# A change to a kernel

A Trainium2 kernel in Tile for eight cores. Each change is traced through the code before it is run; then its result is given, and at the end why.

## The reference

~~~python
import jax, jax.numpy as jnp
from jax import lax
import numpy as np
D_MODEL = 1024
BATCH = 1
SEQ = 1024
DEPTH = 1
HEAD_DIM = 128
HEADS_PER_GROUP = 4
DILATION_GROUPS = ((128, 1), (512, 4), (2048, 16))
N_GROUPS = 3
ATT_WIDTH = HEADS_PER_GROUP * HEAD_DIM
QKV_WIDTH = N_GROUPS * ATT_WIDTH
BAND_BLOCK = 128
LRU_WIDTH = D_MODEL
LRU_BLOCKS = 16
LRU_BLOCK_DIM = LRU_WIDTH // LRU_BLOCKS
CONV_WIDTH = 4
LRU_C = 8.0
N_BRANCHES = 2
NORM_EPS = 1e-6
NEG_INF = -1e30
SPLIT_SIZES = (QKV_WIDTH, QKV_WIDTH, QKV_WIDTH, ATT_WIDTH, LRU_WIDTH, LRU_WIDTH, N_BRANCHES * D_MODEL)
IN_WIDTH = 3 * QKV_WIDTH + ATT_WIDTH + 2 * LRU_WIDTH + N_BRANCHES * D_MODEL
kernel_name = "hybrid_dilated_attn_rglru_block"
def rms_norm(x, gain):
    xf = x.astype(jnp.float32)
    y = xf * lax.rsqrt(jnp.mean(xf * xf, axis=-1, keepdims=True) + NORM_EPS)
    return (y * gain.astype(jnp.float32)).astype(x.dtype)
def dilated_window_group(q, k, v, window, dilation):
    B, S, H, Dh = q.shape
    span = window // dilation
    L = S // dilation
    n_blk = -(-L // BAND_BLOCK)
    Lp = n_blk * BAND_BLOCK
    def to_sub(t):
        t = t.astype(jnp.float32).reshape(B, L, dilation, H, Dh).transpose(0, 2, 1, 3, 4)
        return jnp.pad(t, ((0, 0), (0, 0), (0, Lp - L), (0, 0), (0, 0)))
    def band(t):
        t = jnp.pad(to_sub(t), ((0, 0), (0, 0), (BAND_BLOCK, 0), (0, 0), (0, 0)))
        t = t.reshape(B, dilation, n_blk + 1, BAND_BLOCK, H, Dh)
        return jnp.concatenate([t[:, :, :-1], t[:, :, 1:]], axis=3)
    qs = to_sub(q).reshape(B, dilation, n_blk, BAND_BLOCK, H, Dh)
    kb = band(k)
    vb = band(v)
    s = jnp.einsum('brnqhd,brnkhd->brnhqk', qs, kb) * (Dh ** -0.5)
    qi = jnp.arange(BAND_BLOCK)[:, None] + BAND_BLOCK
    ki = jnp.arange(2 * BAND_BLOCK)[None, :]
    dist = qi - ki
    key_pos = jnp.arange(n_blk)[:, None, None] * BAND_BLOCK + ki[None] - BAND_BLOCK
    valid = (dist >= 0) & (dist <= span) & (key_pos >= 0)
    s = jnp.where(valid[None, None, :, None], s, NEG_INF)
    m = jnp.max(s, axis=-1)
    p = jnp.exp(s - m[..., None])
    l = jnp.sum(p, axis=-1)
    m = jnp.swapaxes(m, -1, -2)
    l = jnp.swapaxes(l, -1, -2)
    o = jnp.einsum('brnhqk,brnkhd->brnqhd', p, vb) / l[..., None]
    def from_sub(t):
        t = t.reshape((B, dilation, Lp) + t.shape[4:])[:, :, :L]
        t = jnp.swapaxes(t, 1, 2)
        return t.reshape((B, S) + t.shape[3:])
    return from_sub(o), from_sub(m), from_sub(l)
def dilated_attention(q, k, v):
    B, S, _ = q.shape
    shp = (B, S, N_GROUPS, HEADS_PER_GROUP, HEAD_DIM)
    qg, kg, vg = q.reshape(shp), k.reshape(shp), v.reshape(shp)
    outs, maxes, dens = [], [], []
    for g, (window, dilation) in enumerate(DILATION_GROUPS):
        o, m, l = dilated_window_group(qg[:, :, g], kg[:, :, g], vg[:, :, g], window, dilation)
        outs.append(o)
        maxes.append(m)
        dens.append(l)
    o = jnp.stack(outs, 0)
    m = jnp.stack(maxes, 0)
    l = jnp.stack(dens, 0)
    wgt = l * jnp.exp(m - jnp.max(m, axis=0, keepdims=True))
    o = jnp.sum(wgt[..., None] * o, axis=0) / jnp.sum(wgt, axis=0)[..., None]
    return o.reshape(B, S, ATT_WIDTH).astype(q.dtype)
def causal_depthwise_conv(u, w, b):
    S = u.shape[1]
    up = jnp.pad(u, ((0, 0), (CONV_WIDTH - 1, 0), (0, 0)))
    y = b
    for j in range(CONV_WIDTH):
        y = y + up[:, CONV_WIDTH - 1 - j: CONV_WIDTH - 1 - j + S] * w[j]
    return y
def rg_lru(u, w_rg, b_rg, w_ig, b_ig, lru_lambda):
    B, S, _ = u.shape
    uf = u.astype(jnp.float32)
    ub = uf.reshape(B, S, LRU_BLOCKS, LRU_BLOCK_DIM)
    r = jax.nn.sigmoid(jnp.einsum('bshi,hij->bshj', ub, w_rg.astype(jnp.float32)).reshape(B, S, LRU_WIDTH) + b_rg.astype(jnp.float32))
    i = jax.nn.sigmoid(jnp.einsum('bshi,hij->bshj', ub, w_ig.astype(jnp.float32)).reshape(B, S, LRU_WIDTH) + b_ig.astype(jnp.float32))
    log_a = -LRU_C * r * jax.nn.softplus(-lru_lambda.astype(jnp.float32))
    a = jnp.exp(log_a)
    xin = jnp.sqrt(-jnp.expm1(2.0 * log_a)) * (i * uf)
    def combine(left, right):
        a1, b1 = left
        a2, b2 = right
        return a1 * a2, a2 * b1 + b2
    _, h = lax.associative_scan(combine, (a, xin), axis=1)
    return h.astype(u.dtype)
def hybrid_layer(x, c, w_mod, b_mod, g_pre, w_in, conv_w, conv_b, w_rg, b_rg, w_ig, b_ig,
                 lru_lambda, w_pa, w_pb, w_o, g_post):
    mod = jax.nn.silu(c) @ w_mod + b_mod
    shift, scale, gate = jnp.split(mod[:, None, :], 3, axis=-1)
    h = rms_norm(x, g_pre) * (1 + scale) + shift
    proj = h @ w_in
    split_at = [int(v) for v in np.cumsum(SPLIT_SIZES)[:-1]]
    q, k, v, g_att, u, g_lru, merge = jnp.split(proj, split_at, axis=-1)
    y_a = (dilated_attention(q, k, v) * jax.nn.silu(g_att)) @ w_pa
    u = causal_depthwise_conv(u, conv_w, conv_b)
    y_b = (rg_lru(u, w_rg, b_rg, w_ig, b_ig, lru_lambda) * jax.nn.silu(g_lru)) @ w_pb
    gate_a, gate_b = jnp.split(jax.nn.sigmoid(merge), N_BRANCHES, axis=-1)
    out = (gate_a * y_a + gate_b * y_b) @ w_o
    return x + gate * rms_norm(out, g_post)
def setup_float32(seed: int = 0) -> dict:
    key = jax.random.key(0)
    ks = jax.random.split(key, 20)
    f32 = jnp.float32
    nrm = lambda k, shape, s: jax.random.normal(k, shape, f32) * s
    u = jax.random.uniform(ks[13], (DEPTH, LRU_WIDTH), f32, 0.9, 0.999)
    a_base = u ** (1.0 / LRU_C)
    lru_lambda = jnp.log(a_base) - jnp.log1p(-a_base)
    return {
        "x": nrm(ks[0], (BATCH, SEQ, D_MODEL), 1.0),
        "c": nrm(ks[1], (BATCH, D_MODEL), 1.0),
        "w_mod": nrm(ks[2], (DEPTH, D_MODEL, 3 * D_MODEL), 0.5 * D_MODEL ** -0.5),
        "b_mod": nrm(ks[3], (DEPTH, 3 * D_MODEL), 0.01),
        "g_pre": 1.0 + nrm(ks[4], (DEPTH, D_MODEL), 0.05),
        "w_in": nrm(ks[5], (DEPTH, D_MODEL, IN_WIDTH), D_MODEL ** -0.5),
        "conv_w": nrm(ks[6], (DEPTH, CONV_WIDTH, LRU_WIDTH), CONV_WIDTH ** -0.5),
        "conv_b": nrm(ks[7], (DEPTH, LRU_WIDTH), 0.01),
        "w_rg": nrm(ks[8], (DEPTH, LRU_BLOCKS, LRU_BLOCK_DIM, LRU_BLOCK_DIM), LRU_BLOCK_DIM ** -0.5),
        "b_rg": nrm(ks[9], (DEPTH, LRU_WIDTH), 0.01),
        "w_ig": nrm(ks[10], (DEPTH, LRU_BLOCKS, LRU_BLOCK_DIM, LRU_BLOCK_DIM), LRU_BLOCK_DIM ** -0.5),
        "b_ig": nrm(ks[11], (DEPTH, LRU_WIDTH), 0.01),
        "lru_lambda": lru_lambda,
        "w_pa": nrm(ks[14], (DEPTH, ATT_WIDTH, D_MODEL), ATT_WIDTH ** -0.5),
        "w_pb": nrm(ks[15], (DEPTH, LRU_WIDTH, D_MODEL), LRU_WIDTH ** -0.5),
        "w_o": nrm(ks[16], (DEPTH, D_MODEL, D_MODEL), D_MODEL ** -0.5),
        "g_post": 1.0 + nrm(ks[17], (DEPTH, D_MODEL), 0.05),
    }
def reference_float32(x, c, w_mod, b_mod, g_pre, w_in, conv_w, conv_b, w_rg, b_rg, w_ig, b_ig,
              lru_lambda, w_pa, w_pb, w_o, g_post):
    for layer in range(DEPTH):
        x = hybrid_layer(x, c, w_mod[layer], b_mod[layer], g_pre[layer], w_in[layer],
                         conv_w[layer], conv_b[layer], w_rg[layer], b_rg[layer],
                         w_ig[layer], b_ig[layer], lru_lambda[layer], w_pa[layer],
                         w_pb[layer], w_o[layer], g_post[layer])
    return x
_drawn_inputs = setup_float32
def setup_float32(seed=0):
    import zlib
    import numpy as np
    out = dict(_drawn_inputs(seed))
    spreads = {}
    factors = {'b_mod': 4.248,
     'g_pre': 3.398,
     'conv_b': 6.839,
     'b_rg': 64.0,
     'b_ig': 58.432,
     'g_post': 4.083}
    for name, (base, spread) in spreads.items():
        noise = np.random.default_rng([zlib.crc32(name.encode()), seed]).standard_normal(out[name].shape)
        drawn = base * np.exp(spread * noise) if base else spread * noise
        out[name] = __import__('jax').numpy.asarray(drawn.astype(out[name].dtype))
    for name, factor in factors.items():
        out[name] = (out[name] * factor).astype(out[name].dtype)
    return out
def setup_inputs():
    return {k: jnp.asarray(v).astype(jnp.bfloat16) for k, v in setup_float32(0).items()}
def reference(**inputs):
    out = reference_float32(**{k: v.astype(jnp.float32) for k, v in inputs.items()})
    return jax.tree.map(lambda v: v.astype(jnp.bfloat16), out)
~~~

## The kernel

This version passes the check below.

~~~python
import concourse.bass as bass
from concourse.libnrt import PhysicalAddress, get_dma_mask_from_physical, logical_to_physical_core_id
from concourse import mybir
F32 = mybir.dt.float32
BF = mybir.dt.bfloat16
AF = mybir.ActivationFunctionType
ALU = mybir.AluOpType
AX = mybir.AxisListType
MESH = ("core_a", "core_b", "hbm")
GROUPS = [list(range(8))]
NEG = -1.0e30
EPS = 1e-6
SCALE = 128.0 ** -0.5
def input_shard_spec():
    return {
        "w_mod": (None, None, MESH),
        "b_mod": (None, MESH),
        "conv_w": (None, None, MESH),
        "conv_b": (None, MESH),
        "w_rg": (None, MESH, None, None),
        "w_ig": (None, MESH, None, None),
        "b_rg": (None, MESH),
        "b_ig": (None, MESH),
        "lru_lambda": (None, MESH),
    }
def kernel(tc, ins, outs):
    nc = tc.nc
    out = outs[0]
    x = ins["x"][0]
    w_in = ins["w_in"][0]
    w_mod = ins["w_mod"][0]
    from contextlib import ExitStack
    with ExitStack() as es:
        es.enter_context(nc.allow_low_precision(reason="bf16 activations"))
        es.enter_context(nc.allow_non_contiguous_dma(reason="weight column slices"))
        dpool = es.enter_context(tc.tile_pool(name="dpool", bufs=1, space=bass.MemoryType.DRAM))
        cst = es.enter_context(tc.sbuf_pool(name="cst", bufs=1))
        wp = es.enter_context(tc.sbuf_pool(name="wp", bufs=1))
        act = es.enter_context(tc.sbuf_pool(name="act", bufs=1))
        tmp = es.enter_context(tc.sbuf_pool(name="tmp", bufs=2))
        ps = es.enter_context(tc.psum_pool(name="ps", bufs=6))
        pacc = es.enter_context(tc.psum_pool(name="pacc", bufs=1))
        E = mybir.EngineType
        es.enter_context(tc.manual_schedule(engines={E.PE, E.Activation, E.DVE, E.Pool, E.SP}))
        def bank(name="mm"):
            return ps.tile([128, 512], F32, tag="bank", name=name)
        c_sb = cst.tile([128, 8], BF, name="c_sb")
        nc.sync.dma_start(out=c_sb[:], in_=ins["c"][0].rearrange("(p k) -> p k", k=8))
        wmod_sb = wp.tile([128, 8, 384], BF, name="wmod_sb", tag="wmod")
        nc.sync.dma_start(out=wmod_sb[:], in_=w_mod.rearrange("(p k) c -> p k c", k=8))
        bmod_sb = cst.tile([1, 384], BF, name="bmod_sb")
        gp8 = cst.tile([8, 128], BF, name="gp8")
        rank_sp = nc.sync.partition_id()
        head = rank_sp // 2
        par_sp = rank_sp % 2
        xv = x.rearrange("(t i two) d -> two t i d", i=128, two=2)
        x_sb = []
        for t in range(4):
            if t % 2 == 0:
                xp = act.tile([128, 2, 1024], BF, name=f"x_{t}", tag=f"x{t}")
            xt = xp[:, t % 2]
            nc.sync.dma_start(out=xt, in_=xv[bass.ds(par_sp, 1), t, :, :].rearrange("o i d -> (o i) d"))
            x_sb.append(xt)
            if t == 1:
                nc.sync.dma_start(out=bmod_sb[:], in_=ins["b_mod"][:, :])
                nc.sync.dma_start(out=gp8[:], in_=ins["g_pre"][0].rearrange("(k p) -> k p", p=128))
        wv = w_in.rearrange("(k p) c -> p k c", p=128)
        def load_cols(name, idx_expr, hold=False, tag=None):
            t = wp.tile([128, 8, 128], BF, name=name, tag=tag or name)
            if hold:
                nc.gpsimd.memset(t[0:1, 0, 0:1], 0.0)
            nc.sync.dma_start(out=t[:], in_=wv[:, :, bass.ds(idx_expr * 128, 128)])
            return t
        nc.scalar.preload_act_table_set("natural_log_exp_and_others")
        ident = cst.tile([128, 128], BF, name="ident")
        nc.gpsimd.memset(ident[:], 1.0)
        nc.gpsimd.affine_select(
            out=ident[:], in_=ident[:], compare_op=ALU.is_equal, fill=0.0, base=0, pattern=[[-1, 128]], channel_multiplier=1
        )
        identf = cst.tile([128, 128], F32, name="identf")
        nc.gpsimd.tensor_copy(identf[:], ident[:])
        ones_bf = cst.tile([128, 128], BF, name="ones_bf")
        nc.vector.memset(ones_bf[:], 1.0)
        zero = cst.tile([128, 384], BF, name="zero")
        nc.vector.memset(zero[:], 0.0)
        epst = cst.tile([128, 1], F32, name="epst")
        nc.vector.memset(epst[:], EPS)
        u_sb = act.tile([128, 1028], F32, name="u_sb")
        nc.vector.memset(u_sb[:, 0:4], 0.0)
        wgate = cst.tile([128, 2, 128], BF, name="wgate")
        nc.vector.memset(wgate[:], 0.0)
        gp24 = cst.tile([24, 128], BF, name="gp24")
        nc.vector.memset(gp24[:], 0.0)
        modall = cst.tile([24, 128], F32, name="modall")
        hT_oth = act.tile([128, 8, 512], BF, name="hT_oth", tag="hTo")
        kv_oth = act.tile([128, 1024], BF, name="kv_oth")
        gR = act.tile([128, 8, 256], BF, name="gR")
        lruR = act.tile([128, 8, 128], BF, name="lruR")
        attR = act.tile([128, 8, 64], BF, name="attR")
        es2 = es.enter_context(ExitStack())
        cc = es2.enter_context(
            tc.collective(
                replica_groups=GROUPS, sems=8,
                shared_outs=[modall[:], hT_oth[:], kv_oth[:], gR[:], lruR[:], attR[:]],
            )
        )
        se = cst.tile([128, 3, 8], F32, name="se")
        nc.scalar.activation(out=se[:, 0], in_=c_sb[:], func=AF.Exp, scale=-1.0)
        nc.vector.tensor_scalar(out=se[:, 1], in0=se[:, 0], scalar1=1e30, scalar2=1.0, op0=ALU.min, op1=ALU.add)
        nc.vector.reciprocal(out=se[:, 2], in_=se[:, 1])
        sc_bf = cst.tile([128, 8], BF, name="sc_bf")
        nc.vector.tensor_mul(out=sc_bf[:], in0=se[:, 2], in1=c_sb[:])
        warm = bank("warm")
        for i_ in range(12):
            nc.tensor.matmul(warm[:, 0:384], lhsT=ones_bf[:], rhs=zero[:], start=True, stop=True)
        pmod = bank("pmod")
        for k in range(8):
            nc.tensor.matmul(pmod[0:1, 0:384], lhsT=sc_bf[:, k : k + 1], rhs=wmod_sb[:, k], start=(k == 0), stop=(k == 7))
        for i_ in range(5):
            nc.tensor.matmul(warm[:, 0:384], lhsT=ones_bf[:], rhs=zero[:], start=True, stop=True)
        modrow = cst.tile([1, 384], F32, name="modrow")
        nc.vector.tensor_add(out=modrow[:], in0=pmod[0:1, 0:384], in1=bmod_sb[:])
        inc = cc.remote_dma_broadcast_einops(
            modall[:], modrow[:], remote_sem=cc.sems[0], repeat="R o (w f) -> S (R o w) f", sizes={"w": 3}
        )
        cc.wait_inc(cc.sems[0], inc, acquire=[modall[:]])
        w_q, w_k, w_v = {}, {}, {}
        w_k[0] = load_cols("wk0", head + 12, hold=True)
        w_v[0] = load_cols("wv0", head + 24)
        w_q[0] = load_cols("wq0", head)
        w_u = load_cols("wu", rank_sp + 40)
        lrows = cst.tile([8, 128], BF, name="lrows")
        nc.sync.dma_start(out=lrows[0:4, :], in_=ins["conv_w"][0])
        for i_, nm in enumerate(("conv_b", "b_rg", "b_ig", "lru_lambda")):
            nc.sync.dma_start(out=lrows[4 + i_ : 5 + i_, :], in_=ins[nm][:, :])
        ss = tmp.tile([128, 4], F32, name="ss")
        ssb = tmp.tile([128, 4], F32, name="ssb")
        ls = tmp.tile([128, 4], F32, name="ls")
        rs = tmp.tile([128, 4], F32, name="rs")
        def sumsq_act(t, lo, hi):
            junk = tmp.tile([128, 1024], BF, name="junk", tag="junk", bufs=2)
            nc.scalar.activation(out=junk[:, 0 : hi - lo], in_=x_sb[t][:, lo:hi], func=AF.Square, accum_out=ss[:, t : t + 1])
        def sumsq_dve(t, lo, hi):
            junk = tmp.tile([128, 512], BF, name="junkd", bufs=1)
            nc.vector.scalar_tensor_tensor(
                out=junk[:, 0 : hi - lo], in0=x_sb[t][:, lo:hi], scalar=1.0, in1=x_sb[t][:, lo:hi], op0=ALU.mult,
                op1=ALU.mult, accum_out=ssb[:, t : t + 1],
            )
        def rstd(lo, hi):
            nc.scalar.activation(out=ls[:, lo:hi], in_=ss[:, lo:hi], func=AF.Ln, scale=1.0 / 1024, bias=epst[:])
            nc.scalar.activation(out=rs[:, lo:hi], in_=ls[:, lo:hi], func=AF.Exp, scale=-0.5)
        sumsq_act(0, 0, 1024)
        sumsq_dve(1, 0, 512)
        sumsq_act(1, 512, 1024)
        nc.vector.tensor_add(out=ss[:, 1:2], in0=ss[:, 1:2], in1=ssb[:, 1:2])
        rstd(0, 2)
        sumsq_dve(2, 512, 1024)
        sumsq_act(2, 0, 512)
        pcol = bank("pcol")
        nc.tensor.matmul(pcol[:, 0:8], lhsT=gp8[:], rhs=ident[0:8, 0:8], start=True, stop=True)
        pmt = bank("pmt")
        nc.tensor.matmul(pmt[:, 0:24], lhsT=modall[:], rhs=identf[0:24, 0:24], start=True, stop=True)
        pmv = pmt[:, 0:24].rearrange("p (w r) -> p w r", w=3)
        for i_ in range(4):
            nc.tensor.matmul(warm[:, 0:384], lhsT=ones_bf[:], rhs=zero[:], start=True, stop=True)
        gcol = cst.tile([128, 8], F32, name="gcol")
        nc.vector.tensor_copy(gcol[:], pcol[:, 0:8])
        shift = cst.tile([128, 8], F32, name="shift")
        gs = cst.tile([128, 8], F32, name="gs")
        nc.vector.tensor_copy(shift[:], pmv[:, 0])
        nc.vector.scalar_tensor_tensor(out=gs[:], in0=pmv[:, 1], scalar=1.0, in1=gcol[:], op0=ALU.add, op1=ALU.mult)
        hT_own = act.tile([128, 8, 512], BF, name="hT_own", tag="hTw")
        diags = [tmp.tile([128, 128], BF, name="dg", bufs=4) for _ in range(4)]
        def diag(t, eng):
            eng.tensor_scalar(out=diags[t][:], in0=ident[:], scalar1=rs[:, t : t + 1], scalar2=None, op0=ALU.mult)
        def transposes(th):
            for k2 in range(4):
                pt = bank("pt")
                for k in (2 * k2, 2 * k2 + 1):
                    o = 256 * (k % 2)
                    for t in range(2):
                        nc.tensor.matmul(
                            pt[:, o + 128 * t : o + 128 * t + 128], lhsT=x_sb[2 * th + t][:, 128 * k : 128 * k + 128],
                            rhs=diags[2 * th + t][:], start=True, stop=True,
                        )
                if th == 0 and k2 == 2:
                    diag(3, nc.vector)
                for k in (2 * k2, 2 * k2 + 1):
                    o = 256 * (k % 2)
                    dst = hT_own[:, k, 256 * th : 256 * th + 256]
                    if k2 % 2 == 0:
                        nc.vector.tensor_scalar(
                            out=dst, in0=pt[:, o : o + 256], scalar1=gs[:, k : k + 1], scalar2=shift[:, k : k + 1],
                            op0=ALU.mult, op1=ALU.add,
                        )
                    else:
                        nc.scalar.activation(
                            out=dst, in_=pt[:, o : o + 256], func=AF.Identity, scale=gs[:, k : k + 1], bias=shift[:, k : k + 1]
                        )
        diag(0, nc.vector)
        diag(1, nc.vector)
        sumsq_dve(3, 512, 1024)
        sumsq_act(3, 0, 512)
        nc.vector.tensor_add(out=ss[:, 2:4], in0=ss[:, 2:4], in1=ssb[:, 2:4])
        rstd(2, 4)
        diag(2, nc.gpsimd)
        transposes(0)
        transposes(1)
        hTs = (hT_own, hT_oth)
        def proj(w, half, name):
            p = bank(name)
            for k in range(8):
                nc.tensor.matmul(p[:], lhsT=w[:, k], rhs=hTs[half][:, k], start=(k == 0), stop=(k == 7))
            return p
        def vproj(g, name):
            p = bank(name)
            for b in range(4):
                for k in range(8):
                    hk = hT_own[:, k]
                    l = hk[:, 128 * b : 128 * b + 128] if g == 0 else gorder(hk, 1)[:, b // 2, b % 2]
                    nc.tensor.matmul(p[:, 128 * b : 128 * b + 128], lhsT=l, rhs=w_v[g][:, k], start=(k == 0), stop=(k == 7))
            return p
        def gorder(ap, g):
            if g == 1:
                return ap.rearrange("p (b i s) -> p s b i", b=2, s=2)
            if g == 2:
                return ap.rearrange("p (l m e) -> p m e l", m=4, e=2)
            return ap
        def gshape(ap, g):
            if g == 1:
                return ap.rearrange("p (s b i) -> p s b i", b=2, s=2)
            if g == 2:
                return ap.rearrange("p (m e l) -> p m e l", m=4, e=2)
            return ap
        kv_own = act.tile([128, 1024], BF, name="kv_own")
        p = bank("pk0")
        pv = bank("pv0")
        for th in range(2):
            for k in range(8):
                nc.tensor.matmul(
                    p[:, 256 * th : 256 * th + 256], lhsT=w_k[0][:, k], rhs=hT_own[:, k, 256 * th : 256 * th + 256],
                    start=(k == 0), stop=(k == 7),
                )
            for b in range(2 * th, 2 * th + 2):
                for k in range(8):
                    nc.tensor.matmul(
                        pv[:, 128 * b : 128 * b + 128], lhsT=hT_own[:, k, 128 * b : 128 * b + 128], rhs=w_v[0][:, k],
                        start=(k == 0), stop=(k == 7),
                    )
        nc.vector.tensor_copy(kv_own[:, 0:512], p[:])
        nc.scalar.activation(out=kv_own[:, 512:1024], in_=pv[:], func=AF.Copy)
        for arm in tc.SwitchCoreId([mybir.EngineType.Pool], n=128):
            dst = PhysicalAddress.from_phys(logical_to_physical_core_id(arm.logical ^ 1, arm.node_id_4), node_id=arm.node_id_4)
            to = dict(pid=dst.pnc, routing_id=dst.rid, dma_engine_mask=get_dma_mask_from_physical(arm.pa.phys, dst.phys))
            for i_ in range(2):
                cc.remote_dma(hT_oth[:, 4 * i_ : 4 * i_ + 4], hT_own[:, 4 * i_ : 4 * i_ + 4], remote_sem=cc.sems[1], **to)
        cc.wait_inc(cc.sems[1], 32, acquire=[hT_oth[:]])
        w_q[1] = load_cols("wq1", head + 4, hold=True)
        w_k[1] = load_cols("wk1", head + 16)
        w_q[2] = load_cols("wq2", head + 8)
        w_k[2] = load_cols("wk2", head + 20)
        for n_, nm in enumerate(("w_rg", "w_ig")):
            for b_ in range(2):
                nc.sync.dma_start(
                    out=wgate[64 * b_ : 64 * b_ + 64, n_, 64 * b_ : 64 * b_ + 64], in_=ins[nm][0, b_]
                )
        for arm in tc.SwitchCoreId([mybir.EngineType.Pool], n=128):
            dst = PhysicalAddress.from_phys(logical_to_physical_core_id(arm.logical ^ 1, arm.node_id_4), node_id=arm.node_id_4)
            to = dict(pid=dst.pnc, routing_id=dst.rid, dma_engine_mask=get_dma_mask_from_physical(arm.pa.phys, dst.phys))
            cc.remote_dma(kv_oth[:], kv_own[:], remote_sem=cc.sems[2], **to)
        cc.wait_inc(cc.sems[2], 16, acquire=[kv_oth[:]])
        w_v[1] = load_cols("wv1", head + 28, hold=True)
        w_v[2] = load_cols("wv2", head + 32)
        w_g = load_cols("wg", rank_sp + 48)
        w_ga = load_cols("wga", head + 36)
        w_m = wp.tile([128, 8, 256], BF, name="wm")
        nc.sync.dma_start(out=w_m[:], in_=wv[:, :, bass.ds(rank_sp * 256 + 7168, 256)])
        wpb_sb = wp.tile([128, 8, 1024], BF, name="wpb_sb")
        nc.sync.dma_start(out=wpb_sb[:], in_=ins["w_pb"][0].rearrange("(k p) c -> p k c", p=128))
        wpa_sb = wp.tile([128, 4, 1024], BF, name="wpa_sb")
        nc.sync.dma_start(out=wpa_sb[:], in_=ins["w_pa"][0].rearrange("(k p) c -> p k c", p=128))
        nc.sync.dma_start(out=gp24[16:24, :], in_=ins["g_post"][0].rearrange("(k p) -> k p", p=128))
        wo_sb = wp.tile([128, 8, 1024], BF, name="wo_sb")
        nc.sync.dma_start(out=wo_sb[:], in_=ins["w_o"][0].rearrange("(k p) c -> p k c", p=128))
        xo_sb = cst.tile([128, 1024], BF, name="xo_sb")
        nc.sync.dma_start(
            out=xo_sb[:], in_=x.rearrange("(s p) d -> s p d", p=128)[bass.ds(rank_sp, 1), :, :].rearrange("o p d -> (o p) d")
        )
        rank = nc.partition_id()
        par = rank % 2
        oth = 1 - par
        def sel(t, base, step, cm, n=128, src=None):
            nc.gpsimd.affine_select(
                out=t, in_=t if src is None else src, compare_op=ALU.is_ge, fill=NEG, base=base,
                pattern=step if isinstance(step, list) else [[step, n]], channel_multiplier=cm,
            )
        mB = cst.tile([128, 5, 128], BF, name="mB")
        sel(mB[:, 0], 0, 1, -1, src=zero[:, :128])
        sel(mB[:, 0], 64, -1, 1)
        sel(mB[:, 1], -64, -1, 1, src=zero[:, :128])
        sel(mB[:, 2], 0, 1, -1, src=zero[:, :128])
        sel(mB[:, 3], 0, -1, 1, src=zero[:, :128])
        sel(mB[:, 4], 0, 1, -1, src=zero[:, :128])
        sel(mB[:, 4, 64:128], -64, [[0, 64]], 1)
        mBo2 = cst.tile([128, 2, 2, 128], BF, name="mBo2")
        for v in range(2):
            sel(mBo2[:, v, 0], -(1 - v), 1, -1, src=zero[:, :128])
            sel(mBo2[:, v, 0], 64 - v, -1, 1)
            sel(mBo2[:, v, 1], -(64 + v), -1, 1, src=zero[:, :128])
        mBo = cst.tile([128, 2, 128], BF, name="mBo")
        nc.gpsimd.tensor_copy(mBo[:].unsqueeze(1), mBo2[:, bass.ds(par, 1)])
        mA0 = cst.tile([128, 2, 192], BF, name="mA0")
        mAo2 = cst.tile([128, 2, 192], BF, name="mAo2")
        sel(mA0[:, 0], 0, 1, -1, 192, src=zero[:, :192])
        sel(mA0[:, 0], 64, -1, 1, 192)
        for v in range(2):
            sel(mAo2[:, v], -v, 1, -1, 192, src=zero[:, :192])
            sel(mAo2[:, v], 63 + v, -1, 1, 192)
        nc.gpsimd.tensor_copy(mA0[:, 1:2], mAo2[:, bass.ds(par, 1)])
        mA0f = cst.tile([128, 2, 128], BF, name="mA0f")
        nc.gpsimd.tensor_copy(mA0f[:], mA0[:, :, 64:192])
        mA1 = cst.tile([128, 384], BF, name="mA1")
        sel(mA1[:, 0:128], 0, -1, 1, src=zero[:, :128])
        sel(mA1[:, 128:256], 0, 1, -1, src=zero[:, :128])
        sel(mA1[:, 256:384], 0, -1, 1, src=zero[:, :128])
        mA2 = cst.tile([128, 128], BF, name="mA2")
        sel(mA2[:], 0, -1, 1, src=zero[:, :128])
        sel(mA2[:, 0:64], 63, [[0, 64]], -1)
        qT, kT = {}, {}
        qT[0] = act.tile([128, 512], BF, name="qT0")
        p = proj(w_q[0], 0, "pq0")
        nc.scalar.activation(out=qT[0][:], in_=p[:], func=AF.Copy)
        plc = bank("plc")
        nc.tensor.matmul(plc[:, 0:8], lhsT=lrows[:], rhs=ident[0:8, 0:8], start=True, stop=True)
        lcol = cst.tile([128, 8], F32, name="lcol")
        nc.vector.tensor_copy(lcol[:], plc[:, 0:8])
        hb = cst.tile([128, 2], F32, name="hb")
        nc.vector.tensor_scalar(out=hb[:], in0=lcol[:, 5:7], scalar1=0.5, scalar2=None, op0=ALU.mult)
        spt = cst.tile([128, 6], F32, name="spt")
        lam = lcol[:, 7:8]
        nc.vector.tensor_scalar(out=spt[:, 0:1], in0=lam, scalar1=-1.0, scalar2=0.0, op0=ALU.mult, op1=ALU.max)
        nc.scalar.activation(out=spt[:, 1:2], in_=lam, func=AF.Abs)
        nc.scalar.activation(out=spt[:, 2:3], in_=spt[:, 1:2], func=AF.Exp, scale=-1.0)
        nc.scalar.activation(out=spt[:, 3:4], in_=spt[:, 2:3], func=AF.Ln, bias=1.0)
        nc.vector.tensor_add(out=spt[:, 4:5], in0=spt[:, 0:1], in1=spt[:, 3:4])
        zc = cst.tile([128, 4], F32, name="zc")
        for i_, m_ in enumerate((4.0, -4.0, -8.0)):
            nc.vector.tensor_scalar(out=zc[:, i_ : i_ + 1], in0=spt[:, 4:5], scalar1=m_, scalar2=None, op0=ALU.mult)
        nc.scalar.preload_act_table_set("exp_and_others")
        uview = u_sb[:, 4:1028].rearrange("p (j two) -> p two j", two=2)
        for half in range(2):
            p = proj(w_u, half, "pu")
            nc.scalar.activation(
                out=uview[:, bass.ds(par if half == 0 else oth, 1), :], in_=p[:].unsqueeze(1), func=AF.Copy
            )
        uc = act.tile([128, 1024], F32, name="uc")
        nc.vector.tensor_scalar(
            out=uc[:], in0=u_sb[:, 4:1028], scalar1=lcol[:, 0:1], scalar2=lcol[:, 4:5], op0=ALU.mult, op1=ALU.add
        )
        for j in range(1, 4):
            nc.vector.scalar_tensor_tensor(
                out=uc[:], in0=u_sb[:, 4 - j : 1028 - j], scalar=lcol[:, j : j + 1], in1=uc[:], op0=ALU.mult, op1=ALU.add
            )
        uc_bf = act.tile([128, 1024], BF, name="uc_bf")
        nc.gpsimd.tensor_copy(uc_bf[:], uc[:])
        kT[0] = (kv_own[:, 0:512], kv_oth[:, 0:512])
        mt = act.tile([128, 12], F32, name="mt")
        def masked_max(col, scores, mask, w):
            jk = tmp.tile([128, 384], F32, name="jk")
            nc.vector.tensor_tensor_reduce(
                out=jk[:, 0:w], in0=scores, in1=mask, scale=-1.0, scalar=3.0e38, op0=ALU.add, op1=ALU.min,
                accum_out=mt[:, col : col + 1],
            )
        for g in (1, 2):
            qT[g] = act.tile([128, 512], BF, name=f"qT{g}")
            p = proj(w_q[g], 0, f"pq{g}")
            nc.scalar.activation(out=gshape(qT[g][:], g), in_=gorder(p[:], g), func=AF.Copy)
            kT[g] = act.tile([128, 512], BF, name=f"kT{g}")
            p = proj(w_k[g], 0, f"pk{g}")
            nc.scalar.activation(out=gshape(kT[g][:], g), in_=gorder(p[:], g), func=AF.Copy)
            if g == 1:
                for b in range(4):
                    pa = bank("pa0")
                    w = 192 if b else 128
                    for e in range(2):
                        lo = 128 * b + 128 - w
                        nc.tensor.matmul(
                            pa[:, e * w : e * w + w], lhsT=qT[0][:, 128 * b : 128 * b + 128], rhs=kT[0][e][:, lo : lo + w],
                            start=True, stop=True,
                        )
                    if b:
                        masked_max(b, pa[:, 0:384], mA0[:].rearrange("p e c -> p (e c)"), 384)
                    else:
                        masked_max(0, pa[:, 0:256], mA0f[:].rearrange("p e c -> p (e c)"), 256)
        tr = act.tile([128, 1024], F32, name="tr", tag="tr")
        ti = act.tile([128, 1024], F32, name="ti")
        for n_, t_ in enumerate((tr, ti)):
            for hh in range(2):
                p = bank("pri")
                nc.tensor.matmul(p[:], lhsT=wgate[:, n_], rhs=uc_bf[:, 512 * hh : 512 * hh + 512], start=True, stop=True)
                nc.scalar.activation(
                    out=t_[:, 512 * hh : 512 * hh + 512], in_=p[:], func=AF.Tanh, scale=0.5, bias=hb[:, n_ : n_ + 1]
                )
        av = act.tile([128, 1024], F32, name="av", tag="x0")
        a2 = act.tile([128, 1024], F32, name="a2", tag="x2")
        nc.scalar.activation(out=av[:], in_=tr[:], func=AF.Exp, scale=zc[:, 1:2], bias=zc[:, 1:2])
        nc.scalar.activation(out=a2[:], in_=tr[:], func=AF.Exp, scale=zc[:, 2:3], bias=zc[:, 2:3])
        nc.scalar.activation(out=tr[:], in_=tr[:], func=AF.Tanh, scale=zc[:, 0:1], bias=zc[:, 0:1])
        for s in range(2):
            pa = bank("pa1")
            o = 256 * s
            nc.tensor.matmul(pa[:, 0:128], lhsT=qT[1][:, o : o + 128], rhs=kT[1][:, o : o + 128], start=True, stop=True)
            nc.tensor.matmul(pa[:, 128:384], lhsT=qT[1][:, o + 128 : o + 256], rhs=kT[1][:, o : o + 256], start=True, stop=True)
            masked_max(4 + 2 * s, pa[:, 0:128], mA1[:, 0:128], 128)
            masked_max(5 + 2 * s, pa[:, 128:384], mA1[:, 128:384], 256)
        pa = bank("pa2")
        for m in range(4):
            sl = slice(128 * m, 128 * m + 128)
            nc.tensor.matmul(pa[:, sl], lhsT=qT[2][:, sl], rhs=kT[2][:, sl], start=True, stop=True)
        for m in range(4):
            masked_max(8 + m, pa[:, 128 * m : 128 * m + 128], mA2[:], 128)
        mtb = act.tile([128, 12], BF, name="mtb")
        nc.vector.tensor_copy(mtb[:], mt[:])
        nc.vector.scalar_tensor_tensor(out=ti[:], in0=ti[:], scalar=1.0, in1=uc[:], op0=ALU.add, op1=ALU.mult)
        v_1 = act.tile([128, 4, 128], BF, name="v_1")
        p = vproj(1, "pv1")
        nc.scalar.activation(out=v_1[:].rearrange("p b c -> p (b c)"), in_=p[:], func=AF.Copy)
        pm = [bank("pm") for _ in range(3)]
        for g in range(3):
            for b in range(4):
                i_ = 4 * g + b
                if g == 0:
                    o = pm[0][:, 128 * b : 128 * b + 128]
                elif g == 1:
                    o = gorder(pm[1][:], 1)[:, b // 2, b % 2]
                else:
                    o = gorder(pm[2][:], 2)[:, b]
                nc.tensor.matmul(
                    o, lhsT=mtb[:, i_ : i_ + 1].broadcast_to([128, 128]),
                    rhs=ident[:] if g < 2 else ident[:].rearrange("p (e l) -> p e l", e=2), start=True, stop=True,
                )
        n1 = tmp.tile([128, 512], F32, name="n1", tag="t512", bufs=3)
        n0 = tmp.tile([128, 512], F32, name="n0", tag="t512", bufs=3)
        nc.vector.tensor_copy(n0[:], pm[0][:])
        nc.vector.tensor_tensor(out=n1[:], in0=pm[1][:], in1=n0[:], op=ALU.min)
        negM = act.tile([128, 512], BF, name="negM")
        nc.vector.tensor_tensor(out=negM[:], in0=pm[2][:], in1=n1[:], op=ALU.min)
        nc.vector.scalar_tensor_tensor(out=tr[:], in0=a2[:], scalar=1.0, in1=tr[:], op0=ALU.add, op1=ALU.mult)
        v_2 = act.tile([128, 4, 128], BF, name="v_2")
        PT = wp.tile([128, 24, 128], BF, name="PT", tag="wmod")
        v_own0 = kv_own[:, 512:1024].rearrange("p (b c) -> p b c", b=4)
        v_oth0 = kv_oth[:, 512:1024].rearrange("p (b c) -> p b c", b=4)
        k0, k1, k2 = kT[0], kT[1], kT[2]
        sets = [
            (mB[:, 0], 0, [(k0[0][:, 128 * b : 128 * b + 128], b, v_own0[:, b]) for b in range(4)]),
            (mBo[:, 0], 0, [(k0[1][:, 128 * b : 128 * b + 128], b, v_oth0[:, b]) for b in range(4)]),
            (mB[:, 1], 0, [(k0[0][:, 128 * b - 128 : 128 * b], b, v_own0[:, b - 1]) for b in range(1, 4)]),
            (mBo[:, 1], 0, [(k0[1][:, 128 * b - 128 : 128 * b], b, v_oth0[:, b - 1]) for b in range(1, 4)]),
            (mB[:, 2], 1, [(k1[:, 128 * b : 128 * b + 128], b, v_1[:, b]) for b in range(4)]),
            (mB[:, 3], 1, [(k1[:, 256 * s : 256 * s + 128], 2 * s + 1, v_1[:, 2 * s]) for s in range(2)]),
            (mB[:, 4], 2, [(k2[:, 128 * b : 128 * b + 128], b, v_2[:, b]) for b in range(4)]),
        ]
        def cols_of(ap, g, bl):
            if g == 0:
                return ap[:, 128 * bl[0] : 128 * (bl[-1] + 1)]
            v = gorder(ap, g)
            if g == 1 and len(bl) == 2:
                return v[:, :, 1, :]
            return v
        pt_off, mms = [], []
        base = 0
        for mask, g, tl in sets:
            n = len(tl)
            bl = [t[1] for t in tl]
            mm = tmp.tile([128, 4, 128], BF, name="mm", bufs=7)
            nv = cols_of(negM[:], g, bl)
            if g == 0:
                nc.vector.tensor_tensor(
                    out=mm[:, 0:n], in0=mask.unsqueeze(1).broadcast_to([128, n, 128]),
                    in1=nv.rearrange("p (n q) -> p n q", q=128), op=ALU.add,
                )
            elif g == 1 and n == 4:
                nc.gpsimd.tensor_tensor(
                    out=mm[:].rearrange("p (s b) q -> p s b q", b=2),
                    in0=mask.unsqueeze(1).unsqueeze(1).broadcast_to([128, 2, 2, 128]), in1=nv, op=ALU.add,
                )
            elif g == 1:
                nc.gpsimd.tensor_tensor(
                    out=mm[:, 0:2], in0=mask.unsqueeze(1).broadcast_to([128, 2, 128]), in1=nv, op=ALU.add,
                )
            else:
                nc.gpsimd.tensor_tensor(
                    out=mm[:].rearrange("p m (e l) -> p m e l", e=2),
                    in0=mask.rearrange("p (e l) -> p e l", e=2).unsqueeze(1).broadcast_to([128, 4, 2, 64]), in1=nv, op=ALU.add,
                )
            mms.append(mm)
            pt_off.append(base)
            base += n
        p = proj(w_v[2], 0, "pv2")
        vT2 = act.tile([128, 512], BF, name="vT2")
        nc.scalar.activation(out=gshape(vT2[:], 2), in_=gorder(p[:], 2), func=AF.Copy)
        nc.scalar.activation(out=tr[:], in_=tr[:], func=AF.Sqrt, scale=0.25)
        hs = a2
        nc.vector.tensor_mul(out=ti[:], in0=ti[:], in1=tr[:])
        nc.vector.tensor_tensor_scan(out=hs[:], data0=av[:], data1=ti[:], initial=0.0, op0=ALU.mult, op1=ALU.add)
        gsl = act.tile([128, 1024], F32, name="gsl")
        gview = gsl[:].rearrange("p (j two) -> p two j", two=2)
        for half in range(2):
            p = proj(w_g, half, "pg")
            tg = tmp.tile([128, 512], F32, name="tg", tag="t512", bufs=3)
            nc.scalar.activation(out=tg[:], in_=p[:], func=AF.Tanh, scale=0.5)
            nc.vector.scalar_tensor_tensor(
                out=gview[:, bass.ds(par if half == 0 else oth, 1), :], in0=tg[:].unsqueeze(1), scalar=1.0,
                in1=p[:].unsqueeze(1), op0=ALU.add, op1=ALU.mult,
            )
        def score_set(si):
            mask, g, tl = sets[si]
            n = len(tl)
            pb = bank("pb")
            for i_, (kt, b, _) in enumerate(tl):
                nc.tensor.matmul(
                    pb[:, 128 * i_ : 128 * i_ + 128], lhsT=kt, rhs=qT[g][:, 128 * b : 128 * b + 128], start=True, stop=True,
                )
            sm = tmp.tile([128, 512], F32, name="sm", tag="t512", bufs=3)
            nc.vector.tensor_add(
                out=sm[:, 0 : 128 * n], in0=pb[:, 0 : 128 * n], in1=mms[si][:, 0:n].rearrange("p n q -> p (n q)")
            )
            nc.scalar.activation(
                out=PT[:, pt_off[si] : pt_off[si] + n].rearrange("p t q -> p (t q)"), in_=sm[:, 0 : 128 * n], func=AF.Exp,
                scale=SCALE,
            )
        p = proj(w_ga, 0, "pga")
        tga = tmp.tile([128, 512], F32, name="tga", tag="t512", bufs=3)
        nc.scalar.activation(out=tga[:], in_=p[:], func=AF.Tanh, scale=0.5)
        sga = act.tile([128, 512], F32, name="sga")
        nc.vector.scalar_tensor_tensor(out=sga[:], in0=tga[:], scalar=1.0, in1=p[:], op0=ALU.add, op1=ALU.mult)
        p2 = bank("pvt")
        for b in range(4):
            nc.tensor.matmul(
                p2[:, 128 * b : 128 * b + 128], lhsT=vT2[:, 128 * b : 128 * b + 128], rhs=ident[:], start=True, stop=True
            )
        nc.scalar.activation(out=v_2[:].rearrange("p b c -> p (b c)"), in_=p2[:], func=AF.Copy)
        lruS = act.tile([128, 8, 128], BF, name="lruS")
        nc.vector.scalar_tensor_tensor(
            out=lruS[:].rearrange("p s t -> p (s t)"), in0=hs[:], scalar=0.5, in1=gsl[:], op0=ALU.mult, op1=ALU.mult
        )
        inc = cc.remote_dma_broadcast_einops(lruR[:], lruS[:], remote_sem=cc.sems[3], rearrange="R p S f -> S p R f")
        cc.wait_inc(cc.sems[3], inc, acquire=[lruR[:]])
        gS = act.tile([128, 8, 2, 64, 2], BF, name="gS")
        for n_ in range(2):
            for half in range(2):
                for si in ((0, 1), (2, 3), (4, 5, 6), ())[2 * n_ + half]:
                    score_set(si)
                if n_ == 1 and half == 1:
                    ps0 = tmp.tile([128, 4, 128], BF, name="ps0", bufs=1)
                    nc.gpsimd.tensor_add(out=ps0[:], in0=PT[:, 0:4], in1=PT[:, 4:8])
                    nc.gpsimd.tensor_add(out=ps0[:, 1:4], in0=ps0[:, 1:4], in1=PT[:, 8:11])
                    nc.gpsimd.tensor_add(out=ps0[:, 1:4], in0=ps0[:, 1:4], in1=PT[:, 11:14])
                p = proj(w_m[:, :, 128 * n_ : 128 * n_ + 128], half, "pm_")
                nc.scalar.activation(
                    out=gS[:, :, n_, :, bass.ds(par if half == 0 else oth, 1)].rearrange("p s j o -> p s (j o)"),
                    in_=p[:].rearrange("p (s j) -> p s j", s=8), func=AF.Tanh, scale=0.5,
                )
        inc = cc.remote_dma_broadcast_einops(
            gR[:], gS[:].rearrange("p s a j t -> p s (a j t)"), remote_sem=cc.sems[4], rearrange="R p S f -> S p R f"
        )
        cc.wait_inc(cc.sems[4], inc, acquire=[gR[:]])
        nc.scalar.preload_act_table_set("natural_log_exp_and_others")
        o_acc = pacc.tile([128, 512], F32, name="o_acc", tag="acc0")
        l_acc = pacc.tile([128, 512], F32, name="l_acc", tag="acc1")
        for si, (mask, g, tl) in enumerate(sets):
            n = len(tl)
            for i_, (_, b, vt) in enumerate(tl):
                if g == 0:
                    o = o_acc[:, 128 * b : 128 * b + 128]
                elif g == 1:
                    o = gorder(o_acc[:], 1)[:, b // 2, b % 2]
                else:
                    o = gorder(o_acc[:], 2)[:, b]
                r = PT[:, pt_off[si] + i_]
                nc.tensor.matmul(
                    o, lhsT=vt, rhs=r if g < 2 else r.rearrange("p (e l) -> p e l", e=2),
                    start=(si == 0 and i_ == 0), stop=(si == len(sets) - 1 and i_ == n - 1), skip_group_check=True,
                )
        lsets = [(ps0[:], 0, range(4))] + [
            (PT[:, pt_off[si] : pt_off[si] + len(sets[si][2])], sets[si][1], [t[1] for t in sets[si][2]]) for si in (4, 5, 6)
        ]
        for si, (rhs, g, bl) in enumerate(lsets):
            nc.tensor.matmul(
                cols_of(l_acc[:], g, bl), lhsT=ones_bf[:],
                rhs=rhs if g < 2 else rhs.rearrange("p m (e l) -> p m e l", e=2),
                start=(si == 0), stop=(si == 3), skip_group_check=True,
            )
        ln_l = tmp.tile([128, 512], F32, name="ln_l", tag="t512", bufs=3)
        nc.scalar.activation(out=ln_l[:], in_=l_acc[:], func=AF.Ln, scale=2.0)
        rl = tmp.tile([128, 512], F32, name="rl", tag="t512", bufs=3)
        nc.scalar.activation(out=rl[:], in_=ln_l[:], func=AF.Exp, scale=-1.0)
        nc.scalar.preload_act_table_set("abs_reciprocal_sqrt_and_small")
        nc.vector.tensor_mul(out=rl[:], in0=rl[:], in1=sga[:])
        attS = act.tile([128, 8, 64], BF, name="attS")
        nc.vector.tensor_mul(out=attS[:].rearrange("p s j -> p (s j)"), in0=o_acc[:], in1=rl[:])
        inc = cc.remote_dma_broadcast_einops(attR[:], attS[:], remote_sem=cc.sems[5], rearrange="R p S f -> S p R f")
        cc.wait_inc(cc.sems[5], inc, acquire=[attR[:]])
        ggr = cst.tile([24, 128], F32, name="ggr")
        nc.vector.tensor_mul(out=ggr[:], in0=modall[:], in1=gp24[:])
        ggd = dpool.tile([8, 128], F32, name="ggd")
        nc.sync.dma_start(out=ggd[:], in_=ggr[16:24, :])
        gg = act.tile([128, 1024], F32, name="gg", tag="gsl")
        nc.sync.dma_start(out=gg[:], in_=ggd[:].rearrange("k p -> (k p)").unsqueeze(0).broadcast_to([128, 1024]))
        mg = act.tile([128, 8, 128], BF, name="mg", tag="kv_own")
        gRv = gR[:].rearrange("p r (a t) -> p (r a) t", a=2)
        ybs = []
        for hh in range(2):
            pb_ = bank("pyb")
            for c4 in range(4):
                c = 4 * hh + c4
                for k in range(8):
                    nc.tensor.matmul(
                        pb_[:, 128 * c4 : 128 * c4 + 128], lhsT=wpb_sb[:, k, 128 * c : 128 * c + 128], rhs=lruR[:, k],
                        start=(k == 0), stop=(k == 7),
                    )
            yb = tmp.tile([128, 4, 128], F32, name="yb", bufs=2)
            nc.vector.scalar_tensor_tensor(
                out=yb[:], in0=gRv[:, 8 + 4 * hh : 12 + 4 * hh], scalar=1.0, in1=pb_[:].rearrange("p (c t) -> p c t", c=4),
                op0=ALU.add, op1=ALU.mult,
            )
            ybs.append(yb)
        for hh in range(2):
            pa_ = bank("pya")
            for c4 in range(4):
                c = 4 * hh + c4
                for k in range(4):
                    nc.tensor.matmul(
                        pa_[:, 128 * c4 : 128 * c4 + 128], lhsT=wpa_sb[:, k, 128 * c : 128 * c + 128],
                        rhs=attR[:, 2 * k : 2 * k + 2].rearrange("p r j -> p j r"), start=(k == 0), stop=(k == 3),
                    )
            yas = []
            for q2 in range(2):
                ya = tmp.tile([128, 2, 128], F32, name="ya", bufs=3)
                nc.vector.scalar_tensor_tensor(
                    out=ya[:], in0=gRv[:, 4 * hh + 2 * q2 : 4 * hh + 2 * q2 + 2], scalar=1.0,
                    in1=pa_[:].rearrange("p (c t) -> p c t", c=4)[:, 2 * q2 : 2 * q2 + 2], op0=ALU.add, op1=ALU.mult,
                )
                yas.append(ya)
            for q2 in range(2):
                nc.vector.tensor_add(
                    out=mg[:, 4 * hh + 2 * q2 : 4 * hh + 2 * q2 + 2], in0=yas[q2][:], in1=ybs[hh][:, 2 * q2 : 2 * q2 + 2]
                )
        NQ = 4
        W = 1024 // NQ
        og = act.tile([128, 1024], F32, name="og", tag="tr")
        fs = cst.tile([128, 4], F32, name="fs")
        fb = cst.tile([128, 4], F32, name="fb")
        po = [bank("po") for _ in range(NQ)]
        for cs in ((0, 1), (2, 3), (4, 5, 6, 7)):
            for n_ in range(NQ):
                for c in cs:
                    nc.tensor.matmul(
                        po[n_][:, 0:W], lhsT=mg[:, c], rhs=wo_sb[:, c, W * n_ : W * n_ + W], start=(c == 0), stop=(c == 7)
                    )
        for n_ in range(NQ):
            sl = slice(W * n_, W * n_ + W)
            junk2 = tmp.tile([128, W], BF, name="junk2", tag="junk", bufs=2)
            nc.scalar.activation(out=junk2[:], in_=po[n_][:, 0:W], func=AF.Square, accum_out=fs[:, n_ : n_ + 1])
            if n_ < NQ - 1:
                nc.vector.tensor_scalar(
                    out=fb[:, n_ : n_ + 1], in0=fs[:, n_ : n_ + 1], scalar1=1.0 / 1024,
                    scalar2=4.0 * EPS if n_ == 0 else fb[:, n_ - 1 : n_], op0=ALU.mult, op1=ALU.add,
                )
            nc.vector.tensor_mul(out=og[:, sl], in0=po[n_][:, 0:W], in1=gg[:, sl])
        nc.scalar.activation(
            out=fb[:, 3:4], in_=fs[:, 3:4], func=AF.Abs_reciprocal_sqrt, scale=1.0 / 1024, bias=fb[:, 2:3]
        )
        ysend = [act.tile([128, 512], BF, name=f"ysend{n_}") for n_ in range(2)]
        yb0 = act.tile([128, 2, 8, W], BF, name="yall0", tag="hTo")
        yb1 = act.tile([128, 2, 8, W], BF, name="yall1", tag="hTw")
        yall = [yb0[:, 0], yb0[:, 1], yb1[:, 0], yb1[:, 1]]
        for n_ in range(NQ):
            sl = slice(W * n_, W * n_ + W)
            nc.vector.scalar_tensor_tensor(
                out=ysend[n_ // 2][:, W * (n_ % 2) : W * (n_ % 2) + W], in0=og[:, sl], scalar=fb[:, 3:4], in1=xo_sb[:, sl],
                op0=ALU.mult, op1=ALU.add,
            )
        es2.close()
        with tc.collective(replica_groups=GROUPS, shared_outs=[yb0[:], yb1[:]], sems=NQ, stream="out") as cc2:
            for arm in tc.SwitchCoreId([mybir.EngineType.Pool], n=128):
                me = arm.logical % 8
                dst = PhysicalAddress.from_phys(logical_to_physical_core_id(arm.logical - me, arm.node_id_4), node_id=arm.node_id_4)
                mask = get_dma_mask_from_physical(arm.pa.phys, dst.phys)
                if me == 0:
                    cc2.wait_entry_barrier(synchronizes=[yb0[:], yb1[:]])
                for n_ in range(NQ if me else 0):
                    cc2.remote_dma(
                        yall[n_][:, me], ysend[n_ // 2][:, W * (n_ % 2) : W * (n_ % 2) + W], remote_sem=cc2.sems[n_], pid=dst.pnc, routing_id=dst.rid,
                        dma_engine_mask=mask,
                    )
            ov = out[0].rearrange("(s p) d -> p s d", p=128)
            with tc.If(rank == 0):
                for n_ in range(2):
                    nc.sync.dma_start(out=ov[:, 0, 512 * n_ : 512 * n_ + 512], in_=ysend[n_][:])
                for n_ in range(NQ):
                    cc2.wait_inc(cc2.sems[n_], 3 * 16 + 4 * 8, acquire=[yall[n_]])
                    nc.sync.dma_start(out=ov[:, 1:8, W * n_ : W * n_ + W], in_=yall[n_][:, 1:8])
~~~

## The check

Each version is built for the chip and then run in the instruction-level simulator with its race detector on. The run must end, and the outputs must be finite and agree with the reference within bounds. A version can fail by a data race, a semaphore race, a deadlock, NaN or inf, wrong values, a read of memory that it has not written, or a refusal by the build. The simulator fills memory that was never written with NaN and refuses most reads of bytes that still belong to an earlier tile. Tile gives a tile its slot at its first write; tiles of one tag take their slots in the order in which the code first writes them, while other ready work may be reordered; a deadlock over slots is found when the kernel is built.

## Change 1, to the kernel above

~~~diff
--- before.py
+++ after.py
@@ -152,10 +152,10 @@
         sumsq_act(0, 0, 1024)
         sumsq_dve(1, 0, 512)
         sumsq_act(1, 512, 1024)
+        sumsq_act(2, 0, 512)
         nc.vector.tensor_add(out=ss[:, 1:2], in0=ss[:, 1:2], in1=ssb[:, 1:2])
+        sumsq_dve(2, 512, 1024)
         rstd(0, 2)
-        sumsq_dve(2, 512, 1024)
-        sumsq_act(2, 0, 512)
         pcol = bank("pcol")
         nc.tensor.matmul(pcol[:, 0:8], lhsT=gp8[:], rhs=ident[0:8, 0:8], start=True, stop=True)
         pmt = bank("pmt")
@@ -164,11 +164,6 @@
         for i_ in range(4):
             nc.tensor.matmul(warm[:, 0:384], lhsT=ones_bf[:], rhs=zero[:], start=True, stop=True)
         gcol = cst.tile([128, 8], F32, name="gcol")
-        nc.vector.tensor_copy(gcol[:], pcol[:, 0:8])
-        shift = cst.tile([128, 8], F32, name="shift")
-        gs = cst.tile([128, 8], F32, name="gs")
-        nc.vector.tensor_copy(shift[:], pmv[:, 0])
-        nc.vector.scalar_tensor_tensor(out=gs[:], in0=pmv[:, 1], scalar=1.0, in1=gcol[:], op0=ALU.add, op1=ALU.mult)
         hT_own = act.tile([128, 8, 512], BF, name="hT_own", tag="hTw")
         diags = [tmp.tile([128, 128], BF, name="dg", bufs=4) for _ in range(4)]
         def diag(t, eng):
@@ -197,11 +192,16 @@
                         nc.scalar.activation(
                             out=dst, in_=pt[:, o : o + 256], func=AF.Identity, scale=gs[:, k : k + 1], bias=shift[:, k : k + 1]
                         )
-        diag(0, nc.vector)
+        diag(0, nc.gpsimd)
         diag(1, nc.vector)
         sumsq_dve(3, 512, 1024)
         sumsq_act(3, 0, 512)
         nc.vector.tensor_add(out=ss[:, 2:4], in0=ss[:, 2:4], in1=ssb[:, 2:4])
+        nc.vector.tensor_copy(gcol[:], pcol[:, 0:8])
+        shift = cst.tile([128, 8], F32, name="shift")
+        gs = cst.tile([128, 8], F32, name="gs")
+        nc.vector.tensor_copy(shift[:], pmv[:, 0])
+        nc.vector.scalar_tensor_tensor(out=gs[:], in0=pmv[:, 1], scalar=1.0, in1=gcol[:], op0=ALU.add, op1=ALU.mult)
         rstd(2, 4)
         diag(2, nc.gpsimd)
         transposes(0)
@@ -556,6 +556,12 @@
                     nc.gpsimd.tensor_add(out=ps0[:], in0=PT[:, 0:4], in1=PT[:, 4:8])
                     nc.gpsimd.tensor_add(out=ps0[:, 1:4], in0=ps0[:, 1:4], in1=PT[:, 8:11])
                     nc.gpsimd.tensor_add(out=ps0[:, 1:4], in0=ps0[:, 1:4], in1=PT[:, 11:14])
+                    ps1 = tmp.tile([128, 512], BF, name="ps1", bufs=1)
+                    nc.vector.tensor_copy(gorder(ps1[:], 2), PT[:, 20:24].rearrange("p m (e l) -> p m e l", e=2))
+                    pg1 = PT[:, 14:18].rearrange("p (s b) q -> p s b q", b=2)
+                    nc.vector.tensor_add(out=gorder(ps1[:], 1), in0=gorder(ps1[:], 1), in1=pg1)
+                    pg1 = gorder(ps1[:], 1)[:, :, 1]
+                    nc.vector.tensor_add(out=pg1, in0=pg1, in1=PT[:, 18:20])
                 p = proj(w_m[:, :, 128 * n_ : 128 * n_ + 128], half, "pm_")
                 nc.scalar.activation(
                     out=gS[:, :, n_, :, bass.ds(par if half == 0 else oth, 1)].rearrange("p s j o -> p s (j o)"),
@@ -582,15 +588,8 @@
                     o, lhsT=vt, rhs=r if g < 2 else r.rearrange("p (e l) -> p e l", e=2),
                     start=(si == 0 and i_ == 0), stop=(si == len(sets) - 1 and i_ == n - 1), skip_group_check=True,
                 )
-        lsets = [(ps0[:], 0, range(4))] + [
-            (PT[:, pt_off[si] : pt_off[si] + len(sets[si][2])], sets[si][1], [t[1] for t in sets[si][2]]) for si in (4, 5, 6)
-        ]
-        for si, (rhs, g, bl) in enumerate(lsets):
-            nc.tensor.matmul(
-                cols_of(l_acc[:], g, bl), lhsT=ones_bf[:],
-                rhs=rhs if g < 2 else rhs.rearrange("p m (e l) -> p m e l", e=2),
-                start=(si == 0), stop=(si == 3), skip_group_check=True,
-            )
+        nc.tensor.matmul(l_acc[:], lhsT=ones_bf[:], rhs=ps1[:], start=True, stop=False)
+        nc.tensor.matmul(l_acc[:], lhsT=ones_bf[:], rhs=ps0[:].rearrange("p b q -> p (b q)"), start=False, stop=True)
         ln_l = tmp.tile([128, 512], F32, name="ln_l", tag="t512", bufs=3)
         nc.scalar.activation(out=ln_l[:], in_=l_acc[:], func=AF.Ln, scale=2.0)
         rl = tmp.tile([128, 512], F32, name="rl", tag="t512", bufs=3)
~~~

### Trace

1. The hunks in the diff's order.
- Hunk 1: `sumsq_act(2, 0, 512)` moves ahead of the `ss[:, 1:2]` add and of `rstd(0, 2)`; `sumsq_dve(2, 512, 1024)` moves ahead of `rstd(0, 2)`. It touches `ss`, `ssb`, tags `junk` and `junkd`.
- Hunk 2: the reads of `pcol` and `pmt` and the tiles `shift`, `gs` leave this place.
- Hunk 3: `diag(0)` goes to `nc.gpsimd`; the removed lines return after the `ss[:, 2:4]` add.
- Hunk 4: a new tile `ps1`, [128, 512] bf16 in `tmp`, one buffer, with one DVE copy and two DVE adds out of `PT[:, 14:24]`.
- Hunk 5: four matmuls into `l_acc` become two full-width ones, from `ps1` and then `ps0`.

2. Hunk 1, columns. `sumsq_act(2)` writes `ss[:, 2:3]`, `sumsq_dve(2)` writes `ssb[:, 2:3]`. The add between them works on column 1 of each, and `rstd(0, 2)` reads columns 0 and 1. Does any read now meet an unwritten column? Column 0 is whole from `sumsq_act(0, 0, 1024)`. Column 1 is ACT's half plus DVE's half before `rstd`. Columns 2 and 3 are first read by `in0=ss[:, 2:4], in1=ssb[:, 2:4]`, after `sumsq_dve(3)` and `sumsq_act(3)`. `x_sb[2]` is loaded far above. All columns are written before they are read.

3. Hunk 1, slots. `junk` has two buffers: t=0 takes slot 0, t=1 slot 1, t=2 slot 0 again, t=3 slot 1. Every writer is ACT and nothing else touches them. `junkd` has one buffer and only DVE writes it, at t=1, 2, 3. The first-write order is the code order, so no slot waits on a later instruction of its own queue.

4. Hunks 2 and 3, names. `transposes` uses `gs` and `shift` as free variables of `kernel`. Is either unbound at a call? The calls `transposes(0)` and `transposes(1)` stand after the moved assignments; the `def` alone evaluates nothing. `gcol` is still made at its old place and first written by the moved copy, before the `gs` instruction reads it. Bound and written in time.

5. PSUM slots with `pcol` and `pmt` held longer. Tag `bank` has six: warm 0, pmod 1, pcol 2, pmt 3. `transposes(0)` asks for four: 4, 5, then 0 and 1. Warm's last matmul comes before the transposes, and pmod's reader is the `modrow` add far above. `transposes(1)` begins by needing slots 2 and 3, which need the moved DVE reads. Could DVE be behind PE there? The three moved instructions precede every DVE instruction of `transposes` in the code, and they need only the `pcol` and `pmt` matmuls, which precede the transposes on PE. No cycle. While DVE reads `pmt`, PE writes other tiles, hence other banks, so the bank collision described in the Trainium skill's "PSUM — Partial Sum Buffer" page has nothing to act on here.

6. Cross-engine waits around `rstd(2, 4)`. DVE order is now: add of column 1, `sumsq_dve(2)`, `diag(1)`, `sumsq_dve(3)`, add of 2:4, `gcol`, `shift`, `gs`. `diag(1)` waits for `rstd(0, 2)` on ACT, which waits for the column 1 add, earlier on DVE. `rstd(2, 4)` waits for the 2:4 add, which precedes the wait for `modall` through `pmt`. Nothing on ACT's path waits on something behind itself. The move even lets ACT run ahead of the collective.

7. `diag(0, nc.gpsimd)`. Operands: `ident` bf16 in SBUF, `rs[:, 0:1]` fp32 in SBUF, output bf16 in SBUF; GpSimd has no PSUM operand here. Does Pool's queue close a loop? Ahead of it stand the modulation broadcast, its wait and the `wk0` hold memset. The broadcast's source `modrow` needs only `pmod` and `bmod_sb`, not any `diag`. Each core sends before it awaits. `diag(0)` then needs `rs` from ACT, and `diag(2)` after it needs `rstd(2, 4)`. Neither path waits on Pool work behind the `diag` that needs it. Tag `dg` has four slots, written in order 0, 1, 2, 3 (3 inside `transposes(0)` as before). It is slower at worst.

8. Hunk 4, are the PT bytes written? Set sizes are 4, 4, 3, 3, 4, 2, 4, so the offsets are 0, 4, 8, 11, 14, 18, 20 and the end is 24. `score_set` runs 0, 1; then 2, 3; then 4, 5, 6 at n_=1, half=0. The new code stands under `if n_ == 1 and half == 1`, after all of them. `PT[:, 20:24]` is set 6, `14:18` set 4, `18:20` set 5. All are written by ACT's Exp, and Tile tracks the reads.

9. Shapes and index meaning. `gorder(ps1[:], 2)` is [128, 4, 2, 64] with column 8l + 2m + e; the copy's input is [128, 4, 2, 64] too, and l spans 64, m 4, e 2, so all 512 columns are written. No unwritten column is left for the adds. `gorder(ps1[:], 1)` is [128, 2, 2, 128] with column 256b + 2i + s. `PT[:, 14:18]` as (s b): tile 0 is s=0, b=0; tile 2 is s=1, b=0. The value matmuls use `gorder(o_acc[:], 1)[:, b // 2, b % 2]` for tile b, the same pairing. Set 5 holds query blocks `2 * s + 1`, that is b=1 for s=0, 1, and `gorder(...)[:, :, 1]` is [128, 2, 128], matching `PT[:, 18:20]`. This equals what the old `cols_of` picked for two entries.

10. Are the strided adds legal and safe in place? Each has at most three free dimensions, all SBUF bf16, all starting at partition 0. The skill's page on DVE scalar operands gives tensor_tensor three 3-D patterns. The mask add takes the same (s, b, i) pattern as its `in1=nv`, though on Pool. Output and `in0` are the identical pattern, so each element is read and written at its own place. The pattern's inner step is 2, outside the 16-bit packed mode, and tensor_tensor has no two-port mode, so the half-split overlap hazard of the VectorE page does not arise. Copy, add, add are same-engine dependencies that need semaphores by that page; Tile places them from its access history.

11. Space and precision. `ps1` adds 1024 bytes. Rough sums: cst about 15 KB, wp 75,776 bytes, act about 79 KB, tmp about 31 KB, near 201 KB against roughly 208 KiB (212,992 bytes); room remains beyond 5 KiB. Rounding: one exact copy and at most two bf16 roundings per element of about 2^-9, then summed over 128 partitions in fp32. `ps0` already makes up to three such roundings, and `allow_low_precision` is entered at the top. The denominator moves by a fraction of a percent at most.

12. Hunk 5. First matmul: `rhs=ps1[:]`, N=512, one bank, start=True clears the bank's bits and overwrites all 512 columns. Second: `ps0` as [128, 512], start=False, adds over the same columns, stop=True. `ps0[:, 0:4]` is fully written by its first Pool add. Is any set lost? Old sum: ps0 (sets 0 to 3) plus sets 4, 5, 6; the new sum has the same terms. `o_acc` is in another bank under its own tag, so its accumulation bits are untouched. `l_acc` is read by the Ln only after both.

13. Removed names: `lsets` has no later use; `cols_of` is still used for `negM`. The DVE wait for set 6's Exp does not stall ACT's next Tanh, because that depends only on PE's `pm_`; PE's next projections wait only for bank slots that ACT and earlier DVE work free. No loop.

14. Weighing. No fault was met. The riskiest new access is the in-place strided add on `gorder(ps1[:], 1)`: its columns are all filled beforehand by the group 2 copy, and its index pairing is closed by `gorder(o_acc[:], 1)[:, b // 2, b % 2]`. The remaining doubt is an unseen build check on the DVE add. The forecast is a pass.

Verdict before the run: it passes the check (chance of passing: 92 in 100).

### Result

The version passed the check.

## Why change 1 passed

A near version gave wrong values:

~~~text
AssertionError: relative error 1.551228e-01 > 2e-2
assert 0.15512276524645496 < 0.02
~~~

From that version to this one:

~~~diff
--- before.py
+++ after.py
@@ -560,6 +560,7 @@
                     nc.vector.tensor_copy(gorder(ps1[:], 2), PT[:, 20:24].rearrange("p m (e l) -> p m e l", e=2))
                     pg1 = PT[:, 14:18].rearrange("p (s b) q -> p s b q", b=2)
-                    nc.vector.tensor_add(out=pg1[:, :, 1], in0=pg1[:, :, 1], in1=PT[:, 18:20])
                     nc.vector.tensor_add(out=gorder(ps1[:], 1), in0=gorder(ps1[:], 1), in1=pg1)
+                    pg1 = gorder(ps1[:], 1)[:, :, 1]
+                    nc.vector.tensor_add(out=pg1, in0=pg1, in1=PT[:, 18:20])
                 p = proj(w_m[:, :, 128 * n_ : 128 * n_ + 128], half, "pm_")
                 nc.scalar.activation(
~~~

The new code needs the group 1 sums for the denominator, but `PT` has a second reader. After it, the value loop takes `r = PT[:, pt_off[si] + i_]` for every set, so `PT[:, 14:18]` must still hold only set 4's probabilities. The line that keeps this right is `pg1 = gorder(ps1[:], 1)[:, :, 1]`: it rebinds the name to `ps1`, so the last add writes there. Apart from the two in-place adds, `ps1` is read only by the first `l_acc` matmul.

The near version had `out=pg1[:, :, 1]` while `pg1` was still the view of `PT[:, 14:18]`. That adds set 5, `PT[:, 18:20]`, into tiles 15 and 17. The denominator stays right, since both sets still reach `ps1` once. The numerator does not: set 5's weights multiply `v_1[:, 2 * s]` as they should, and again `v_1[:, 2 * s + 1]` through set 4's altered tiles. Everything is finite and ordered, which fits a message of only `relative error 1.551228e-01 > 2e-2`. The deciding rule comes from the code: a view written in place changes what later readers of its tile get.

Filling is safe too: the copy through `gorder(ps1[:], 2)` covers all 512 columns before either add.

The trace in hindsight. The forecast was right. Steps 8, 9 and 12 decided it: all of `PT[:, 14:24]` is written, the columns pair with `o_acc`'s, and the denominator keeps its terms. No step asked whether `PT` stays unchanged for the value matmuls, the point on which the near version failed. Step 7 is false at "the modulation broadcast, its wait" as work standing on Pool's queue: `cc.wait_inc(cc.sems[0], inc, acquire=[modall[:]])` executes nothing there and later accesses of `modall` wait, so "Each core sends before it awaits" has nothing to order on Pool there. Step 14 left an unseen build check on the DVE add open; the pass settles that for this add. A chip run: not run.

To carry over. When partial sums are folded into a buffer that another computation still reads unsummed, check which tile the output view names at that line, and follow every later reader of that tile.
